# A change to a kernel

A Trainium2 kernel in Tile for eight cores. Each change is traced through the code before it is run; then its result is given, and at the end why.

## The inputs

From the reference program:

~~~python
D_MODEL = 1024
BATCH = 1
SEQ = 512
DEPTH = 1
DEC_BATCH = 1
DEC_SEQ = 512
PAST_LEN = 128
GRID_W = 64
QBLK = 128
D_PLE = 256
EPS = 1e-6
H_A = 4
DH_A = 64
W_A = H_A * 2 * DH_A
H_B = 8
KV_B = 2
REP_B = H_B // KV_B
DH_B = 64
W_B = H_B * DH_B
ROPE_THETA = 10000.0
H_C = 8
DH_C = 64
W_C = H_C * DH_C
NA_ROWS = 8
NA_COLS = 16
T5_BUCKETS = 32
T5_MAX_DIST = 128
IN_SIZES = (
    2 * H_A * DH_A, 2 * H_A * DH_A, W_A, W_A,
    W_B, KV_B * DH_B, KV_B * DH_B, W_B,
    W_C, W_C, W_C, W_C,
    3 * D_MODEL,
)
IN_W = sum(IN_SIZES)
kernel_name = "hybrid_diff_gqa_natten_encoder"
_drawn_inputs = setup_float32
def setup_float32(seed: int = 0) -> dict:
    key = jax.random.key(0)
    ks = jax.random.split(key, 20)
    f32 = jnp.float32
    def nrm(k, shape, scale):
        return jax.random.normal(k, shape, f32) * scale
    return {
        "x_prompt": nrm(ks[0], (BATCH, SEQ, D_MODEL), 1.0),
        "x_sample": nrm(ks[1], (DEC_BATCH, DEC_SEQ, D_MODEL), 1.0),
        "p_prompt": nrm(ks[2], (DEPTH, BATCH, SEQ, D_PLE), 1.0),
        "p_sample": nrm(ks[3], (DEPTH, DEC_BATCH, DEC_SEQ, D_PLE), 1.0),
        "t5_table": nrm(ks[4], (T5_BUCKETS, 2 * H_A), 0.2),
        "pre_norm_g": 1.0 + nrm(ks[5], (DEPTH, D_MODEL), 0.1),
        "w_in": nrm(ks[6], (DEPTH, D_MODEL, IN_W), D_MODEL ** -0.5),
        "lambda_qk": nrm(ks[7], (DEPTH, 4, DH_A), 0.1),
        "subln_g": 1.0 + nrm(ks[8], (DEPTH, 2 * DH_A), 0.1),
        "q_norm_g": 1.0 + nrm(ks[9], (DEPTH, DH_B), 0.1),
        "k_norm_g": 1.0 + nrm(ks[10], (DEPTH, DH_B), 0.1),
        "na_rpb": nrm(ks[11], (DEPTH, H_C, 2 * NA_ROWS - 1, 2 * NA_COLS - 1), 0.2),
        "w_branch_a": nrm(ks[12], (DEPTH, W_A, D_MODEL), W_A ** -0.5),
        "w_branch_b": nrm(ks[13], (DEPTH, W_B, D_MODEL), W_B ** -0.5),
        "w_branch_c": nrm(ks[14], (DEPTH, W_C, D_MODEL), W_C ** -0.5),
        "w_out": nrm(ks[15], (DEPTH, D_MODEL, D_MODEL), D_MODEL ** -0.5),
        "post_norm_g": 1.0 + nrm(ks[16], (DEPTH, D_MODEL), 0.1),
        "w_ple_proj": nrm(ks[17], (DEPTH, D_PLE, D_MODEL), D_PLE ** -0.5),
        "w_ple_gate": nrm(ks[18], (DEPTH, D_MODEL, D_MODEL), D_MODEL ** -0.5),
    }
def setup_float32(seed=0):
    import zlib
    import numpy as np
    out = dict(_drawn_inputs(seed))
    spreads = {}
    factors = {'q_norm_g': 8.0, 'k_norm_g': 8.0, 'na_rpb': 3.795}
    for name, (base, spread) in spreads.items():
        noise = np.random.default_rng([zlib.crc32(name.encode()), seed]).standard_normal(out[name].shape)
        drawn = base * np.exp(spread * noise) if base else spread * noise
        out[name] = __import__('jax').numpy.asarray(drawn.astype(out[name].dtype))
    for name, factor in factors.items():
        out[name] = (out[name] * factor).astype(out[name].dtype)
    return out
def setup_inputs():
    return {k: jnp.asarray(v).astype(jnp.bfloat16) for k, v in setup_float32(0).items()}
~~~

## The kernel

This version passes the check below.

~~~python
import math
import numpy as np
import concourse.bass as bass
from concourse import mybir
from concourse.kernels.custom_comms.operand import DstId, remote_transfer
from concourse.libnrt import PhysicalAddress, get_dma_mask_from_physical, logical_to_physical_core_id
BF = mybir.dt.bfloat16
F32 = mybir.dt.float32
ACTF = mybir.ActivationFunctionType
ALU = mybir.AluOpType
AX = mybir.AxisListType
GROUPS = [list(range(8))]
ENGINES = {
    mybir.EngineType.SP, mybir.EngineType.Pool, mybir.EngineType.PE, mybir.EngineType.DVE, mybir.EngineType.Activation,
}
EPS = 1e-6
NEG = -1e30
def input_shard_spec():
    return {}
def _t5_onehot():
    rel = np.arange(-511, 512)
    nb, max_exact = 16, 8
    ret = np.where(rel > 0, nb, 0)
    n = np.abs(rel)
    nf = np.maximum(n, 1).astype(np.float32)
    large = max_exact + (
        np.log(nf / np.float32(max_exact)) / np.float32(math.log(128 / max_exact)) * np.float32(nb - max_exact)
    ).astype(np.int32)
    large = np.minimum(large, nb - 1)
    bucket = ret + np.where(n < max_exact, n, large)
    oh = np.zeros((32, 1024), np.float32)
    oh[bucket, np.arange(1023)] = 1.0
    return oh
def _rope():
    t = np.arange(512)
    row, col = (t // 64).astype(np.float32), (t % 64).astype(np.float32)
    inv = np.float32(10000.0) ** (-np.arange(16, dtype=np.float32) / np.float32(16))
    ang = np.stack([row[:, None] * inv, col[:, None] * inv], axis=1)
    ang = np.stack([ang, ang], axis=2)
    cos, sin = np.cos(ang), np.sin(ang).copy()
    sin[:, :, 0, :] *= -1.0
    return cos.reshape(512, 64), sin.reshape(512, 64)
LINES = 8
def _route_to_rank0(arm):
    rank = arm.logical % 8
    node = arm.node_id_4 & 1
    first = arm.logical - rank
    target = logical_to_physical_core_id(first, node, trn_type="TRN2")
    legal = get_dma_mask_from_physical(arm.pa.phys, target)
    use = [e for e in range(16) if legal >> e & 1][-LINES:]
    assert len(use) == LINES and target // 8 == arm.pa.phys // 8
    return rank, PhysicalAddress.from_phys(target), sum(1 << e for e in use)
def _np_bf16(a):
    return np.asarray(a).astype(mybir.dt.np(BF))
def kernel(tc, ins, outs):
    nc = tc.nc
    xp, xs = ins["x_prompt"], ins["x_sample"]
    w_in = ins["w_in"]
    pid = nc.partition_id()
    s = pid % 2
    j = pid // 2
    kvg = pid // 4
    ident_d = nc.inline_tensor(_np_bf16(np.eye(128)), name="c_ident")
    oh_d = nc.inline_tensor(_np_bf16(_t5_onehot()), name="c_onehot")
    cos, sin = _rope()
    rope_np = np.stack([cos, sin], axis=1).reshape(4, 128, 2, 64).transpose(1, 2, 0, 3)
    rope_d = nc.inline_tensor(np.ascontiguousarray(rope_np.astype(np.float32)), name="c_rope")
    qc = np.arange(64)
    sc = np.clip(qc - 8, 0, 48)
    ok = (qc[None, :] >= sc[:, None]) & (qc[None, :] < sc[:, None] + 16)
    cm = np.where(ok, 0.0, NEG)[::-1]
    cmask_d = nc.inline_tensor(_np_bf16(np.concatenate([cm, cm], 0)), name="c_cmask")
    scr_a = nc.dram_tensor("scr_a", [2, 1024], BF)
    scr_c = nc.dram_tensor("scr_c", [2, 576], BF)
    zpad_d = nc.inline_tensor(_np_bf16(np.zeros((2, 48))), name="c_zpad")
    zpad2_d = nc.inline_tensor(_np_bf16(np.zeros((2, 63))), name="c_zpad2")
    with (
        tc.sbuf_pool(name="cst", bufs=1) as cp,
        tc.sbuf_pool(name="wrk", bufs=2) as wk,
        tc.psum_pool(name="ps", bufs=2) as ps,
    ):
        warm = cp.tile([128, 1], F32, name="warm")
        nc.vector.memset(warm[:], 0.0)
        nc.scalar.activation(warm[:], warm[:], ACTF.Exp)
        ident = cp.tile([128, 128], BF, name="ident")
        nc.scalar.dma_start(out=ident[:], in_=ident_d[:, :])
        xt = cp.tile([128, 4, 1024], BF, name="xt", tag="s0")
        x_parts = [slice(0, 1), slice(1, 2), slice(2, 4)]
        x_loads = [
            [
                nc.sync.dma_start(
                    out=xt[:, r, :],
                    in_=src[0, r.start * 128:r.stop * 128, :].rearrange("(a p) d -> p a d", p=128), cond=cond,
                ).ins
                for r in x_parts
            ]
            for src, cond in ((xp, s == 0), (xs, s != 0))
        ]
        for first, second in zip(*x_loads):
            tc.declare_no_dep(second, first, reason="only one of the two runs")
        def reads_x(ins, rb):
            for loads in x_loads:
                tc.add_manual_dep(
                    ins, loads[min(rb, 2)].name,
                    mybir.DependencyInfo(mybir.DependencyClass.Sync, mybir.DependencyReason.DATA),
                )
        t5t = cp.tile([32, 2], BF, name="t5t")
        oh = cp.tile([32, 1024], BF, name="oh", tag="thg")
        preg = cp.tile([128, 8], BF, name="preg")
        gq = cp.tile([128, 4, 64], BF, name="gq")
        rope = cp.tile([128, 2, 4, 64], F32, name="rope", tag="mT")
        cmask = cp.tile([128, 64], BF, name="cmask")
        lam_in = cp.tile([128, 4, 64], BF, name="lam_in")
        sgc = cp.tile([128, 1], BF, name="sgc")
        fb = cp.tile([128, 2, 16, 64], BF, name="fb")
        v = cp.tile([128, 4, 5, 66], BF, name="v")
        identf = cp.tile([128, 128], F32, name="identf")
        nhalf = cp.tile([128, 16], F32, name="nhalf")
        preg32 = cp.tile([128, 8], F32, name="preg32")
        tz = cp.tile([128, 2, 896], BF, name="tz")
        relb = cp.tile([2, 1024], BF, name="relb", tag="mtile")
        tcols = [j * 128, 512 + j * 128, 3328 + j * 128, 3840 + j * 128, 1536 + j * 128, 2816 + j * 128, 4864 + j * 128]
        wTall = cp.tile([128, 8, 8, 128], BF, name="wTall", tag="s1")
        wT = [wTall[:, i] for i in range(7)]
        wV = cp.tile([128, 8, 512], BF, name="wV", tag="s2")
        xo = cp.tile([128, 1024], BF, name="xo")
        po = cp.tile([128, 256], BF, name="po")
        def wslice(col, n):
            return w_in[0, :, bass.ds(col, n)].rearrange("(k p) n -> p k n", p=128)
        def ldT(i):
            nc.sync.dma_start(out=wT[i], in_=wslice(tcols[i], 128))
        def rsqrt(out, in_, n):
            nc.gpsimd.tensor_tensor(out=out, in0=in_, in1=nhalf[:, 0:n], op=ALU.pow)
        ssq = cp.tile([128, 8], F32, name="ssq")
        rx = cp.tile([128, 8], F32, name="rx")
        hT = cp.tile([128, 8, 512], BF, name="hT", tag="s3")
        def row_factor(src, i, eng):
            junk = wk.tile([128, 1024], BF, name="junk")
            if eng:
                r = nc.scalar.activation(junk[:], src, ACTF.Square, accum_out=ssq[:, i:i + 1])
            else:
                r = nc.vector.tensor_tensor_reduce(
                    out=junk[:], in0=src, in1=src, scale=1.0, scalar=0.0, op0=ALU.mult, op1=ALU.add,
                    accum_out=ssq[:, i:i + 1],
                )
            if i < 4:
                reads_x(r.ins, i)
        def rsqrt_rows(a, b):
            nc.vector.tensor_scalar(
                out=ssq[:, a:b], in0=ssq[:, a:b], scalar1=1.0 / 1024, scalar2=EPS, op0=ALU.mult, op1=ALU.add
            )
            rsqrt(rx[:, a:b], ssq[:, a:b], b - a)
        flip = [0]
        def evac(out, in_):
            flip[0] ^= 1
            if flip[0]:
                nc.scalar.copy(out=out, in_=in_)
            else:
                nc.vector.tensor_copy(out=out, in_=in_)
        def x_block(rb, act):
            src, dst, rows = xt[:, rb, :], hT, slice(rb * 128, (rb + 1) * 128)
            for kg in range(2):
                tp = ps.tile([128, 4, 128], BF, name="tp0", tag=["tp", "S", "o", "pj"][rb], bufs=2)
                for k in range(4):
                    t = nc.tensor.transpose(tp[:, k, :], src[:, (kg * 4 + k) * 128:(kg * 4 + k + 1) * 128], ident[:])
                    reads_x(t.ins, rb)
                if kg and act:
                    for k in range(4):
                        nc.scalar.activation(
                            dst[:, 4 + k, rows], tp[:, k, :], ACTF.Copy, scale=preg32[:, 4 + k:5 + k]
                        )
                else:
                    nc.vector.tensor_tensor(
                        out=dst[:, kg * 4:kg * 4 + 4, rows], in0=tp[:],
                        in1=preg[:, kg * 4:kg * 4 + 4].unsqueeze(2).to_broadcast([128, 4, 128]), op=ALU.mult,
                    )
        RB = cp.tile([128, 512], F32, name="RB", tag="x1T")
        bqk = cp.tile([128, 4, 192], F32, name="bqk", tag="x1")
        bk, bq = bqk[:, :, 0:64], bqk[:, :, 64:192]
        def token_proj(rb, part):
            p = ps.tile([128, 512], F32, name="pj", bufs=2)
            c = part * 256
            for k in range(8):
                nc.tensor.matmul(
                    p[:, 0:256], lhsT=hT[:, k, rb * 128:(rb + 1) * 128], rhs=wV[:, k, c:c + 256],
                    start=(k == 0), stop=(k == 7),
                )
            if part == 0:
                nc.scalar.activation(bqk[:, rb, :], p[:, 64:256], ACTF.Copy, scale=rx[:, rb:rb + 1])
                nc.vector.tensor_scalar(
                    out=v[:, rb, 2, 0:64], in0=p[:, 0:64], scalar1=rx[:, rb:rb + 1], scalar2=None, op0=ALU.mult
                )
            else:
                pv4 = p[:, 0:256].rearrange("p (g d) -> p g d", d=64)
                nc.scalar.activation(v[:, rb, 0:2, 0:64], pv4[:, 0:2], ACTF.Copy, scale=rx[:, rb:rb + 1])
                nc.vector.tensor_scalar(
                    out=v[:, rb, 3:5, 0:64], in0=pv4[:, 2:4], scalar1=rx[:, rb:rb + 1], scalar2=None, op0=ALU.mult
                )
        def projT(i):
            p = ps.tile([128, 512], F32, name="pj", bufs=2)
            for k in range(8):
                nc.tensor.matmul(p[:], lhsT=wT[i][:, k, :], rhs=hT[:, k, :], start=(k == 0), stop=(k == 7))
            return p
        def proj_halves(i, then):
            p = ps.tile([128, 512], F32, name="pj", bufs=2)
            for k in range(8):
                nc.tensor.matmul(p[:], lhsT=wT[i][:, k, :], rhs=hT[:, k, :], start=(k == 0), stop=(k == 7))
                if k == 3:
                    yield
            then(p)
            yield
        def evac_qk(p, scale, name, rev=0):
            t = cp.tile([128, 512], BF, name=name)
            o, a, r = t[:], p[:], RB[:]
            if rev:
                o, a, r = (z.rearrange("p (a b) -> p a b", b=rev) for z in (o, a, r))
                o = o[:, :, ::-1]
            nc.vector.scalar_tensor_tensor(out=o, in0=a, scalar=scale, in1=r, op0=ALU.mult, op1=ALU.mult)
            return t
        ysend = [cp.tile([128, 512], BF, name=f"ysend{b}") for b in range(3)]
        yrecv = [cp.tile([128, 8, 64], BF, name=f"yrecv{b}") for b in range(3)]
        gT = [None] * 3
        def gate(b, p):
            gx = wk.tile([128, 512], BF, name="gx")
            nc.vector.tensor_tensor(out=gx[:], in0=p[:], in1=RB[:], op=ALU.mult)
            th = wk.tile([128, 512], BF, name="th")
            nc.scalar.activation(th[:], gx[:], ACTF.Tanh, scale=0.5)
            g = cp.tile([128, 512], BF, name=f"gT{b}")
            nc.vector.scalar_tensor_tensor(out=g[:], in0=th[:], scalar=1.0, in1=gx[:], op0=ALU.add, op1=ALU.mult)
            if b == 0:
                nc.vector.tensor_scalar(out=g[:], in0=g[:], scalar1=sg4[:], scalar2=None, op0=ALU.mult)
            gT[b] = g
        with tc.manual_schedule(engines=ENGINES):
            nc.vector.memset(nhalf[:], -0.5)
            with nc.allow_non_contiguous_dma(reason="small"):
                nc.gpsimd.dma_start(out=preg[:], in_=ins["pre_norm_g"][0, :].rearrange("(k p) -> p k", p=128))
                nc.gpsimd.dma_start(out=t5t[:], in_=ins["t5_table"][:, bass.ds(j * 2, 2)])
            nc.scalar.dma_start(out=oh[:], in_=oh_d[:, :])
            nc.gpsimd.dma_start(
                out=scr_c[:, 48:513],
                in_=ins["na_rpb"][0, bass.ds(j * 2, 2), :, :].rearrange("h a b -> h (a b)"),
            )
            nc.scalar.dma_start(out=scr_c[:, 0:48], in_=zpad_d[:, :])
            nc.gpsimd.dma_start(out=scr_c[:, 513:576], in_=zpad2_d[:, :])
            nc.scalar.dma_start(out=gq[:, 0, :], in_=ins["q_norm_g"][0, :].partition_broadcast(128))
            nc.gpsimd.dma_start(out=gq[:, 2, :], in_=ins["k_norm_g"][0, :].partition_broadcast(128))
            nc.gpsimd.dma_start(out=cmask[:], in_=cmask_d[:, :])
            nc.gpsimd.dma_start(out=lam_in[:], in_=ins["lambda_qk"][0, :, :].partition_broadcast(128))
            with nc.allow_non_contiguous_dma(reason="small"):
                nc.gpsimd.dma_start(out=sgc[:], in_=ins["subln_g"][0, :].unsqueeze(1))
            nc.gpsimd.tensor_copy(out=identf[:], in_=ident[:])
            for a in range(2):
                nc.gpsimd.memset(fb[:, :, 15 * a:15 * a + 1, :], 0.0)
            nc.gpsimd.memset(v[:, :, 0:2, 64:66], 1.0)
            nc.gpsimd.memset(v[:, :, 2:5, 64:66], 2.0)
            nc.sync.dma_start(out=wV[:, :, 64:128], in_=wslice(2560 + kvg * 64, 64))
            nc.sync.dma_start(out=wV[:, :, 128:256], in_=wslice(2048 + j * 128, 128))
            nc.sync.dma_start(out=wV[:, :, 0:64], in_=wslice(2688 + kvg * 64, 64))
            nc.sync.dma_start(out=rope[:], in_=rope_d[:, :, :, :])
            for a in range(2):
                for h in range(2):
                    nc.sync.dma_start(
                        out=fb[a * 64:(a + 1) * 64, h, a:a + 15, :],
                        in_=bass.AP(scr_c, h * 576, [[1, 64], [31, 15], [1, 64]]),
                    )
            ldT(0)
            ldT(1)
            nc.vector.tensor_copy(out=preg32[:], in_=preg[:])
            gsw = gq[:].rearrange("p (i c) (a h f) -> p i c a h f", c=2, a=2, h=2)
            for i in range(2):
                for hh in range(2):
                    nc.gpsimd.tensor_copy(out=gsw[:, i, 1, :, hh, :], in_=gsw[:, i, 0, :, 1 - hh, :])
            for rb in range(4):
                x_block(rb, rb < 3)
            row_factor(xt[:, 0, :], 0, False)
            row_factor(xt[:, 1, :], 1, True)
            rsqrt_rows(0, 2)
            row_factor(xt[:, 2, :], 2, True)
            row_factor(xt[:, 3, :], 3, False)
            rsqrt_rows(2, 4)
            tabq = cp.tile([128, 2, 4, 2, 64], F32, name="tabq", tag="wpe")
            tabk = cp.tile([128, 2, 4, 64], F32, name="tabk")
            for c in range(2):
                nc.gpsimd.tensor_tensor(
                    out=tabk[:, c], in0=rope[:, c], in1=gq[:, 2 + c, :].unsqueeze(1).to_broadcast([128, 4, 64]),
                    op=ALU.mult,
                )
                for h in range(2):
                    nc.vector.scalar_tensor_tensor(
                        out=tabq[:, c, :, h, :], in0=rope[:, c], scalar=0.125,
                        in1=gq[:, c, :].unsqueeze(1).to_broadcast([128, 4, 64]), op0=ALU.mult, op1=ALU.mult,
                    )
            sqk = cp.tile([128, 4, 3], F32, name="sqk")
            rqk = cp.tile([128, 4, 3], F32, name="rqk")
            sq = cp.tile([128, 4, 192], F32, name="sq", tag="pe")
            k32 = cp.tile([128, 4, 64], F32, name="k32", tag="rpk")
            k2 = cp.tile([128, 4, 64], F32, name="k2", tag="rp2")
            q32 = cp.tile([128, 4, 128], F32, name="q32", tag="wg5")
            q2 = cp.tile([128, 4, 128], F32, name="q2", tag="wg4")
            def rope_swap(eng, out, x, tab, rb):
                xv = x[:, rb].rearrange("p (g h f) -> p g h f", h=2, f=16)
                sv = tab[:, rb].rearrange("p (g h f) -> p g h f", h=2, f=16)
                tv = out[:, rb].rearrange("p (g h f) -> p g h f", h=2, f=16)
                for hh in range(2):
                    eng.tensor_tensor(out=tv[:, :, hh, :], in0=xv[:, :, 1 - hh, :], in1=sv[:, :, hh, :], op=ALU.mult)
            tq = [tabq[:, c].rearrange("p a h d -> p a (h d)") for c in range(2)]
            for rb in range(4):
                token_proj(rb, 0)
                nc.scalar.activation(sq[:, rb, :], bqk[:, rb, :], ACTF.Square)
                rope_swap(nc.gpsimd, k2, bk, tabk[:, 1], rb)
                nc.vector.reduce_sum(
                    out=sqk[:, rb, :], in_=sq[:, rb, :].rearrange("p (h d) -> p h d", d=64), axis=AX.X
                )
                rope_swap(nc.vector if rb % 2 else nc.gpsimd, q2, bq, tq[1], rb)
                if rb % 2:
                    sl = slice(rb - 1, rb + 1)
                    nc.vector.tensor_scalar(
                        out=sqk[:, sl], in0=sqk[:, sl], scalar1=1.0 / 64, scalar2=EPS, op0=ALU.mult, op1=ALU.add
                    )
                    rsqrt(
                        rqk[:, sl].rearrange("p a b -> p (a b)"), sqk[:, sl].rearrange("p a b -> p (a b)"), 6
                    )
                if rb == 1:
                    nc.vector.tensor_tensor(out=q32[:, 0:2], in0=bq[:, 0:2], in1=tq[0][:, 0:2], op=ALU.mult)
            nc.vector.tensor_tensor(out=k32[:], in0=bk, in1=tabk[:, 0], op=ALU.mult)
            nc.vector.tensor_tensor(out=k32[:], in0=k32[:], in1=k2[:], op=ALU.add)
            nc.vector.tensor_tensor(out=q32[:, 2:4], in0=bq[:, 2:4], in1=tq[0][:, 2:4], op=ALU.mult)
            nc.vector.tensor_tensor(out=q32[:], in0=q32[:], in1=q2[:], op=ALU.add)
            rps = ps.tile([128, 512], F32, name="pj", bufs=2)
            for rb in range(4):
                nc.tensor.matmul(
                    rps[:, rb * 128:(rb + 1) * 128], lhsT=rx[:, rb:rb + 1].to_broadcast([128, 128]), rhs=identf[:],
                    start=True, stop=True,
                )
            nc.scalar.copy(out=RB[:], in_=rps[:])
            relp = [ps.tile([2, 512], F32, name="S", bufs=2) for _ in range(2)]
            for c in range(2):
                nc.tensor.matmul(relp[c][:], lhsT=t5t[:], rhs=oh[:, c * 512:(c + 1) * 512], start=True, stop=True)
                nc.scalar.copy(out=relb[:, c * 512:(c + 1) * 512], in_=relp[c][:])
            nc.sync.dma_start(out=wV[:, :, 256:384], in_=wslice(1024 + j * 128, 128))
            nc.sync.dma_start(out=wV[:, :, 384:512], in_=wslice(4352 + j * 128, 128))
            ldT(5)
            ldT(4)
            nc.sync.dma_start(out=scr_a[:, :], in_=relb[:])
            pq = projT(0)
            pk = projT(1)
            kn = cp.tile([128, 4, 2, 64], BF, name="kn")
            nc.vector.tensor_tensor(out=k32[:], in0=k32[:], in1=rqk[:, :, 0:1].to_broadcast([128, 4, 64]), op=ALU.mult)
            nc.scalar.copy(out=kn[:, :, 0, :], in_=k32[:])
            qn = [cp.tile([128, 4, 2, 64], BF, name=f"qn{h}", tag=f"yo{h}") for h in range(2)]
            for h in range(2):
                for dd in range(2):
                    nc.vector.tensor_tensor(
                        out=qn[h][:, :, dd, :], in0=q32[:, :, h * 64:(h + 1) * 64],
                        in1=rqk[:, :, 1 + h:2 + h].to_broadcast([128, 4, 64]), op=ALU.mult,
                    )
                if h == 0:
                    nc.vector.tensor_tensor(out=kn[:, :, 1, :], in0=k32[:], in1=kn[:, :, 0, :], op=ALU.subtract)
            aqT = evac_qk(pq, 0.125, "aqT", 128)
            akT = evac_qk(pk, 1.0, "akT")
            def tok2T(src, name):
                tp = ps.tile([128, 4, 128], BF, name="tp", bufs=2)
                for rb in range(4):
                    nc.tensor.transpose(tp[:, rb, :], src[:, rb].rearrange("p h d -> p (h d)"), ident[:])
                t = cp.tile([128, 512], BF, name=name)
                nc.scalar.copy(out=t[:], in_=tp[:].rearrange("p a d -> p (a d)"))
                return t
            bkT = tok2T(kn, "bkT")
            bqT = [tok2T(qn[h], f"bqT{h}") for h in range(2)]
        tc.no_sync_barrier()
        wg = [cp.tile([128, 8, 512], BF, name=f"wg{c}", tag="s0" if c == 0 else f"wg{c}") for c in range(6)]
        wb = cp.tile([128, 12, 1024], BF, name="wb")
        with tc.manual_schedule(engines={mybir.EngineType.SP, mybir.EngineType.Pool}):
            for i in (2, 3, 6):
                ldT(i)
            for h, (xx, pp) in enumerate([(xp, ins["p_prompt"]), (xs, ins["p_sample"])]):
                nc.sync.dma_start(out=xo[h * 64:(h + 1) * 64, :], in_=xx[0, bass.ds(pid * 64, 64), :])
                nc.sync.dma_start(out=po[h * 64:(h + 1) * 64, :], in_=pp[0, 0, bass.ds(pid * 64, 64), :])
            nc.sync.dma_start(out=tz[:], in_=bass.AP(scr_a, 0, [[1, 128], [1024, 2], [1, 896]]))
            big = []
            def load(out, in_):
                big.append(nc.sync.dma_start(out=out, in_=in_).ins)
                if len(big) > 2:
                    tc.add_manual_dep(
                        big[-1], big[-3].name,
                        mybir.DependencyInfo(mybir.DependencyClass.Sync, mybir.DependencyReason.DATA),
                    )
            for c in (1, 2, 3, 4, 5, 0):
                load(wg[c][:], w_in[0, :, 5376 + c * 512:5376 + (c + 1) * 512].rearrange("(k p) n -> p k n", p=128))
            for b in (1, 0, 2):
                load(
                    wb[:, 4 * b:4 * b + 4, :],
                    ins[f"w_branch_{'abc'[b]}"][0, :, :].rearrange("(k p) n -> p k n", p=128),
                )
            lprod = cp.tile([128, 2, 64], F32, name="lprod")
            lamv = lam_in[:].rearrange("p (a b) d -> p a b d", a=2)
            nc.gpsimd.tensor_tensor(out=lprod[:], in0=lamv[:, :, 0, :], in1=lamv[:, :, 1, :], op=ALU.mult)
            lsum = cp.tile([128, 2], F32, name="lsum")
            nc.vector.reduce_sum(out=lsum[:], in_=lprod[:], axis=AX.X)
            lexp = cp.tile([128, 2], F32, name="lexp")
            nc.scalar.activation(lexp[:], lsum[:], ACTF.Exp)
            nlam = cp.tile([128, 1], F32, name="nlam")
            nc.vector.scalar_tensor_tensor(
                out=nlam[:], in0=lexp[:, 1:2], scalar=-0.2, in1=lexp[:, 0:1], op0=ALU.add, op1=ALU.subtract
            )
            sg4 = cp.tile([128, 1], F32, name="sg4")
            nc.vector.tensor_scalar(out=sg4[:], in0=sgc[:], scalar1=0.4, scalar2=None, op0=ALU.mult)
            for h in range(2):
                nc.gpsimd.tensor_tensor(
                    out=fb[:, h], in0=fb[:, h], in1=cmask[:].unsqueeze(1).to_broadcast([128, 16, 64]), op=ALU.add
                )
            def softmax(S, bias_ap, total=None):
                nmx = wk.tile([128, 1], F32, name="nmx", bufs=6)
                P = wk.tile([128, 512], BF, name="P", bufs=4)
                if bias_ap is not None:
                    t = wk.tile([128, 512], F32, name="t", tag="t", bufs=3)
                    nc.vector.tensor_tensor_reduce(
                        out=t[:], in0=S[:], in1=bias_ap, scale=-1.0, scalar=3.0e38, op0=ALU.add, op1=ALU.min,
                        accum_out=nmx[:],
                    )
                    nc.scalar.activation(P[:], t[:], ACTF.Exp, bias=nmx[:], scale=-1.0, accum_out=total)
                else:
                    nc.vector.tensor_reduce(out=nmx[:], in_=S[:], axis=AX.X, op=ALU.max, negate=True)
                    nc.scalar.activation(P[:], S[:], ACTF.Exp, bias=nmx[:], scale=1.0)
                return P
            def transposed(P):
                tp = ps.tile([128, 4, 128], BF, name="tp", bufs=2)
                for kb in range(4):
                    nc.tensor.transpose(tp[:, kb, :], P[:, kb * 128:(kb + 1) * 128], ident[:])
                PT = wk.tile([128, 4, 128], BF, name="PT", bufs=3)
                nc.vector.tensor_copy(out=PT[:], in_=tp[:])
                return PT
            def pv(PT, v, n):
                o = ps.tile([128, 512], F32, name="o", bufs=2)
                for kb in range(4):
                    nc.tensor.matmul(o[:, 0:n], lhsT=PT[:, kb, :], rhs=v(kb), start=(kb == 0), stop=(kb == 3))
                return o
            def finish(b, qb, yn):
                rev = [128, 128, 64][b]
                def rows(ap):
                    ap = ap.rearrange("p (a r) -> p a r", r=rev)
                    return ap if b == 1 else ap[:, :, ::-1]
                tp = ps.tile([128, 4, 128], BF, name="tp", bufs=2)
                nc.tensor.transpose(tp[:, 0, :], yn[:], ident[:])
                nc.vector.tensor_tensor(
                    out=rows(ysend[b][:, qb * 128:(qb + 1) * 128]), in0=tp[:, 0, :].rearrange("p (a r) -> p a r", r=rev),
                    in1=rows(gT[b][:, qb * 128:(qb + 1) * 128]), op=ALU.mult,
                )
            def exchange(cc, b):
                inc = cc.remote_dma_broadcast_einops(
                    yrecv[b][:], ysend[b][:], remote_sem=cc.sems[b], rearrange="R p (S r) -> S p R r", sizes={"r": 64}
                )
                cc.wait_inc(cc.sems[b], inc, acquire=[yrecv[b][:]])
            class TileA:
                def __init__(self, qb, m):
                    self.qb, self.m = qb, m
                def scores(self):
                    m, qb = self.m, self.qb
                    S = ps.tile([128, 512], F32, name="S", bufs=2)
                    i = nc.tensor.matmul(
                        S[:], lhsT=aqT[m * 64:(m + 1) * 64, qb * 128:(qb + 1) * 128], rhs=akT[m * 64:(m + 1) * 64, :],
                        start=True, stop=True,
                    )
                    off = 384 - 128 * qb
                    self.l = wk.tile([128, 1], F32, name="rl", bufs=6)
                    self.P = softmax(S, tz[:, m, off:off + 512], self.l[:])
                    heads_a[qb, m] = self
                    return i
                def turn(self):
                    if self.m == 0:
                        return
                    first = heads_a[self.qb, 0]
                    c = wk.tile([128, 1], F32, name="c")
                    nc.vector.reciprocal(out=c[:], in_=self.l[:])
                    nc.vector.scalar_tensor_tensor(
                        out=c[:], in0=c[:], scalar=first.l[:], in1=nlam[:], op0=ALU.mult, op1=ALU.mult
                    )
                    both = wk.tile([128, 512], BF, name="both")
                    nc.vector.scalar_tensor_tensor(
                        out=both[:], in0=self.P[:], scalar=c[:], in1=first.P[:], op0=ALU.mult, op1=ALU.add
                    )
                    self.PT = transposed(both)
                def values(self):
                    if self.m == 0:
                        return
                    o = pv(self.PT, lambda kb: v[:, kb, 0:2, 0:64], 128)
                    rl = wk.tile([128, 1], F32, name="rl", bufs=6)
                    nc.vector.reciprocal(out=rl[:], in_=heads_a[self.qb, 0].l[:])
                    y = wk.tile([128, 128], F32, name="y")
                    nc.scalar.activation(y[:], o[:, 0:128], ACTF.Copy, scale=rl[:])
                    ss = wk.tile([128, 1], F32, name="ss")
                    junk = wk.tile([128, 128], F32, name="junk2")
                    nc.vector.tensor_tensor_reduce(
                        out=junk[:], in0=y[:], in1=y[:], scale=1.0, scalar=0.0, op0=ALU.mult, op1=ALU.add,
                        accum_out=ss[:],
                    )
                    nc.vector.tensor_scalar(
                        out=ss[:], in0=ss[:], scalar1=1.0 / 128, scalar2=EPS, op0=ALU.mult, op1=ALU.add
                    )
                    r = wk.tile([128, 1], F32, name="r")
                    rsqrt(r[:], ss[:], 1)
                    yn = wk.tile([128, 128], BF, name="yn")
                    nc.vector.tensor_scalar(out=yn[:], in0=y[:], scalar1=r[:], scalar2=None, op0=ALU.mult)
                    return lambda: finish(0, self.qb, yn)
            class TileBC:
                def __init__(self, b, qb, h, qk, vv, bias):
                    self.a = (b, qb, h, qk, vv, bias)
                def scores(self):
                    b, qb, h, qk, vv, bias = self.a
                    S = ps.tile([128, 512], F32, name="S", bufs=2)
                    ql, kr = qk(h)
                    i = nc.tensor.matmul(S[:], lhsT=ql[:, qb * 128:(qb + 1) * 128], rhs=kr, start=True, stop=True)
                    self.P = softmax(S, bias(h, qb))
                    return i
                def turn(self):
                    self.PT = transposed(self.P)
                def values(self):
                    b, qb, h, qk, vv, bias = self.a
                    o = pv(self.PT, lambda kb: vv(h, kb), 65)
                    if h == 0:
                        heads_bc[b, qb] = wk.tile([128, 128], BF, name="yn")
                    yn = heads_bc[b, qb]
                    rl = wk.tile([128, 1], F32, name="rl", bufs=6)
                    nc.vector.reciprocal(out=rl[:], in_=o[:, 64:65])
                    nc.scalar.activation(yn[:, h * 64:(h + 1) * 64], o[:, 0:64], ACTF.Copy, scale=rl[:])
                    if h == 1:
                        return lambda: finish(b, qb, yn)
            heads_a, heads_bc, late = {}, {}, {}
            tiles = [
                TileBC(1, qb, h, lambda h: (bqT[h][:], bkT[:]), lambda h, kb: v[:, kb, 2, 0:65], lambda h, qb: None)
                for qb in range(4) for h in range(2)
            ]
            tiles += [TileA(qb, m) for qb in range(4) for m in range(2)]
            tiles += [
                TileBC(
                    2, qb, h, lambda h: (late["cqT"][h * 64:(h + 1) * 64, :], late["ckT"][h * 64:(h + 1) * 64, :]),
                    lambda h, kb: v[:, kb, 3 + h, 0:65],
                    lambda h, qb: fb[:, h, 7 - 2 * qb:15 - 2 * qb, :].rearrange("p a k -> p (a k)"),
                )
                for qb in range(4) for h in range(2)
            ]
            thg = cp.tile([128, 6, 512], BF, name="thg")
            hTo = cp.tile([128, 8, 128], BF, name="hTo")
            pT = cp.tile([128, 2, 128], BF, name="pT")
            rxh = cp.tile([128, 1], F32, name="rxh")
            xoT = cp.tile([128, 8, 128], BF, name="xoT")
            def own_rows():
                row_factor(xo[:], 4, True)
                rsqrt_rows(4, 5)
                nc.vector.tensor_scalar(out=rxh[:], in0=rx[:, 4:5], scalar1=0.5, scalar2=None, op0=ALU.mult)
                for kg in range(2):
                    tp = ps.tile([128, 4, 128], BF, name="tp", bufs=2)
                    for k in range(4):
                        nc.tensor.transpose(tp[:, k, :], xo[:, (kg * 4 + k) * 128:(kg * 4 + k + 1) * 128], ident[:])
                    nc.vector.tensor_tensor(
                        out=hTo[:, kg * 4:kg * 4 + 4, :], in0=tp[:],
                        in1=preg[:, kg * 4:kg * 4 + 4].unsqueeze(2).to_broadcast([128, 4, 128]), op=ALU.mult,
                    )
                    nc.scalar.copy(out=xoT[:, kg * 4:kg * 4 + 4, :], in_=tp[:])
                tp = ps.tile([128, 4, 128], BF, name="tp", bufs=2)
                for k in range(2):
                    nc.tensor.transpose(tp[:, k, :], po[:, k * 128:(k + 1) * 128], ident[:])
                nc.vector.tensor_copy(out=pT[:], in_=tp[:, 0:2, :])
            def own_gate(c):
                p = ps.tile([128, 512], F32, name="pj", bufs=2)
                for k in range(8):
                    nc.tensor.matmul(p[:], lhsT=hTo[:, k, :], rhs=wg[c][:, k, :], start=(k == 0), stop=(k == 7))
                    if k == 3:
                        yield
                nc.scalar.activation(thg[:, c, :], p[:], ACTF.Tanh, scale=rxh[:])
                yield
            def last_loads():
                late["wpe"] = wpe = cp.tile([128, 2, 1024], BF, name="wpe")
                load(wpe[:], ins["w_ple_proj"][0, :, :].rearrange("(k p) n -> p k n", p=128))
                late["wo"] = wo = cp.tile([128, 8, 1024], BF, name="wo", tag="s1")
                for i in range(2):
                    load(
                        wo[:, 4 * i:4 * i + 4, :],
                        ins["w_out"][0, i * 512:(i + 1) * 512, :].rearrange("(k p) n -> p k n", p=128),
                    )
                late["pgb"] = pgb = cp.tile([128, 1024], BF, name="pgb", tag="rp2")
                load(pgb[:], ins["post_norm_g"][0, :].partition_broadcast(128))
                late["wpg"] = [cp.tile([128, 4, 1024], BF, name=f"wpg{i}", tag=f"s{2 + i}") for i in range(2)]
                for i in range(2):
                    load(
                        late["wpg"][i][:],
                        ins["w_ple_gate"][0, i * 512:(i + 1) * 512, :].rearrange("(k p) n -> p k n", p=128),
                    )
            def ple(c):
                if c == 0:
                    late["pe"] = cp.tile([128, 1024], BF, name="pe")
                p = ps.tile([128, 512], F32, name="pj", bufs=2)
                for k in range(2):
                    nc.tensor.matmul(
                        p[:], lhsT=pT[:, k, :], rhs=late["wpe"][:, k, c * 512:(c + 1) * 512], start=(k == 0), stop=(k == 1)
                    )
                if c == 0:
                    late["xope"] = cp.tile([128, 1024], F32, name="xope", tag="wg4")
                sl = slice(c * 512, (c + 1) * 512)
                nc.scalar.activation(late["pe"][:, sl], p[:], ACTF.Copy, scale=0.5)
                nc.vector.scalar_tensor_tensor(
                    out=late["xope"][:, sl], in0=p[:], scalar=0.5, in1=xo[:, sl], op0=ALU.mult, op1=ALU.add
                )
            def own_x(c):
                if c == 0:
                    late["ax"] = cp.tile([128, 1024], F32, name="ax", tag="wg3")
                p = ps.tile([128, 512], F32, name="pj", bufs=2)
                for k in range(8):
                    nc.tensor.matmul(
                        p[:], lhsT=xoT[:, k, :], rhs=late["wpg"][k // 4][:, k % 4, c * 512:(c + 1) * 512],
                        start=(k == 0), stop=(k == 7),
                    )
                    if k == 3:
                        yield
                nc.scalar.copy(out=late["ax"][:, c * 512:(c + 1) * 512], in_=p[:])
                yield
            prs = {}
            def branch(b, c):
                p = ps.tile([128, 512], F32, name="pj", bufs=2)
                for k in range(4):
                    nc.tensor.matmul(
                        p[:], lhsT=yrecv[b][:, 2 * k:2 * k + 2, :].rearrange("p a r -> p (a r)"),
                        rhs=wb[:, 4 * b + k, c * 512:(c + 1) * 512], start=(k == 0), stop=(k == 3),
                    )
                prs[b, c] = pr = wk.tile([128, 512], BF, name="pr", bufs=6)
                nc.vector.scalar_tensor_tensor(
                    out=pr[:], in0=thg[:, 2 * b + c, :], scalar=1.0, in1=p[:], op0=ALU.add, op1=ALU.mult
                )
            def branch_sum(c):
                prs["s", c] = a2 = wk.tile([128, 512], BF, name="a2")
                nc.vector.tensor_tensor(out=a2[:], in0=prs[0, c][:], in1=prs[1, c][:], op=ALU.add)
            def once(*fs):
                for f in fs:
                    f()
                yield
            def put(name, f):
                return lambda p: late.__setitem__(name, f(p))
            gates = [proj_halves(4 + b, lambda p, b=b: gate(b, p)) for b in range(3)]
            av = [once(lambda rb=rb: token_proj(rb, 1)) for rb in range(4)]
            fill = [[av[0]]]
            cq = proj_halves(2, put("cqT", lambda p: evac_qk(p, 0.125, "cqT", 64)))
            ck = proj_halves(3, put("ckT", lambda p: evac_qk(p, 1.0, "ckT")))
            own = [own_gate(c) for c in range(6)]
            fill += [[cq, av[1]], [cq], [ck, av[2]], [ck], [once(own_rows), gates[0]], [gates[0], av[3]], [gates[2]]]
            fill += [[gates[2], once(last_loads)]]
            for c in (1, 2, 3, 4, 5, 0):
                fill += [[own[c]], [own[c]]]
            ax = [own_x(c) for c in range(2)]
            fill += [[once(lambda: ple(0), lambda: ple(1), lambda: branch(1, 0))], [once(lambda: branch(1, 1)), ax[0]]]
            fill += [[ax[0], once(lambda: branch(0, 0), lambda: branch_sum(0))]]
            with tc.collective(replica_groups=GROUPS, shared_outs=[y[:] for y in yrecv], sems=3) as cc:
                ahead = [tiles[0].scores(), tiles[1].scores()]
                for _ in gates[1]:
                    pass
                tiles[0].turn()
                done = {}
                def complete(i):
                    if done.get(i):
                        done[i]()
                    for last, b in ((15, 1), (15, 0), (23, 2)):
                        if i == last:
                            exchange(cc, b)
                for i, t in enumerate(tiles):
                    if i + 2 < len(tiles):
                        ahead.append(tiles[i + 2].scores())
                    if i + 1 < len(tiles):
                        tiles[i + 1].turn()
                    complete(i - 1)
                    done[i] = t.values()
                    for g in fill[i]:
                        with tc.issue_after(ahead[min(i + 2, 23)].ins):
                            next(g)
                complete(23)
            branch(0, 1)
            branch_sum(1)
            for _ in ax[1]:
                pass
            wo, wpg, pgb, pe, xope, axs = (late[n] for n in ("wo", "wpg", "pgb", "pe", "xope", "ax"))
            every = [cp.tile([128, 2, 8, 256], BF, name=f"every{c}", tag=f"wg{c + 1}") for c in range(2)]
            with tc.collective(replica_groups=GROUPS, shared_outs=[e[:] for e in every], sems=4, stream="out") as cc:
                mtile = cp.tile([128, 1024], BF, name="mtile")
                mT = cp.tile([128, 8, 128], BF, name="mT")
                zg = cp.tile([128, 1024], BF, name="zg", tag="x1")
                zT = cp.tile([128, 8, 128], BF, name="zT", tag="x1T")
                def transpose_half(src, dst, c, act):
                    tp = ps.tile([128, 4, 128], BF, name="tp", bufs=2)
                    for k in range(4):
                        nc.tensor.transpose(tp[:, k, :], src[:, (c * 4 + k) * 128:(c * 4 + k + 1) * 128], ident[:])
                    (nc.scalar.copy if act else nc.vector.tensor_copy)(out=dst[:, c * 4:c * 4 + 4, :], in_=tp[:])
                halves = [slice(0, 512), slice(512, 1024)]
                for c in range(2):
                    branch(2, c)
                    nc.vector.tensor_tensor(out=mtile[:, halves[c]], in0=prs["s", c][:], in1=prs[2, c][:], op=ALU.add)
                for c in range(2):
                    transpose_half(mtile, mT, c, True)
                zp = [ps.tile([128, 512], F32, name="S", bufs=2) for _ in range(2)]
                for kg in range(2):
                    for c in range(2):
                        for k in range(4 * kg, 4 * kg + 4):
                            nc.tensor.matmul(
                                zp[c][:], lhsT=mT[:, k, :], rhs=wo[:, k, halves[c]], start=(k == 0), stop=(k == 7)
                            )
                zs = cp.tile([128, 2], F32, name="zs")
                for c in range(2):
                    nc.vector.tensor_tensor(out=zg[:, halves[c]], in0=zp[c][:], in1=pgb[:, halves[c]], op=ALU.mult)
                    transpose_half(zg, zT, c, c == 0)
                    junk = wk.tile([128, 512], BF, name="junk3", tag="junk")
                    nc.scalar.activation(junk[:], zp[c][:], ACTF.Square, accum_out=zs[:, c:c + 1])
                zt = cp.tile([128, 1], F32, name="zt")
                nc.vector.tensor_tensor(out=zt[:], in0=zs[:, 0:1], in1=zs[:, 1:2], op=ALU.add)
                nc.vector.tensor_scalar(
                    out=zt[:], in0=zt[:], scalar1=1.0 / 1024, scalar2=4 * EPS, op0=ALU.mult, op1=ALU.add
                )
                zr = cp.tile([128, 1], F32, name="zr")
                rsqrt(zr[:], zt[:], 1)
                bp = [ps.tile([128, 512], F32, name="bp", tag="pj" if i < 2 else "o", bufs=2) for i in range(4)]
                for i, ks in ((0, (0, 4)), (1, (0, 4)), (0, (4, 8)), (1, (4, 8)), (2, (0, 8)), (3, (0, 8))):
                    for k in range(*ks):
                        nc.tensor.matmul(
                            bp[i][:, 0:256], lhsT=zT[:, k, :], rhs=wpg[k // 4][:, k % 4, i * 256:(i + 1) * 256],
                            start=(k == 0), stop=(k == 7),
                        )
                x1pe = cp.tile([128, 1024], BF, name="x1pe", tag="wg5")
                yos, ths = [], []
                def out_gate(i):
                    sl = slice(i * 256, (i + 1) * 256)
                    l = wk.tile([128, 256], F32, name="gl", tag="gx")
                    nc.vector.scalar_tensor_tensor(
                        out=l[:], in0=bp[i][:, 0:256], scalar=zr[:], in1=axs[:, sl], op0=ALU.mult, op1=ALU.add
                    )
                    ths.append(wk.tile([128, 256], BF, name="gth", tag="th"))
                    nc.scalar.activation(ths[i][:], l[:], ACTF.Tanh, scale=0.5)
                def out_row(i):
                    sl = slice(i * 256, (i + 1) * 256)
                    nc.vector.scalar_tensor_tensor(
                        out=x1pe[:, sl], in0=zg[:, sl], scalar=zr[:], in1=xope[:, sl], op0=ALU.mult, op1=ALU.add
                    )
                def out_sum(i):
                    sl = slice(i * 256, (i + 1) * 256)
                    u = wk.tile([128, 256], BF, name="gu", tag="a2")
                    nc.vector.tensor_tensor(out=u[:], in0=ths[i][:], in1=pe[:, sl], op=ALU.mult)
                    yo = cp.tile([128, 256], BF, name=f"yo_{i}", tag=f"yo{i}")
                    nc.vector.tensor_tensor(out=yo[:], in0=u[:], in1=x1pe[:, sl], op=ALU.add)
                    yos.append(yo)
                out_row(0)
                for i in range(4):
                    out_gate(i)
                    if i < 3:
                        out_row(i + 1)
                    if i:
                        out_sum(i - 1)
                out_sum(3)
                for arm in tc.SwitchCoreId([mybir.EngineType.Pool], n=256):
                    rank, at, mask = _route_to_rank0(arm)
                    for i in range(4):
                        cc.remote_dma_fused([
                            remote_transfer(
                                dst_ids=[DstId(rid=at.rid, pnc=at.pnc)], dma_engine_mask=mask,
                                remote_sem=cc.sems[i].sem, src=yos[i][:], dst=every[i // 2][:, i % 2, rank, :],
                            )
                        ])
                    if rank == 0:
                        for i in range(4):
                            cc.wait_inc(cc.sems[i], 8 * LINES, acquire=[every[i // 2][:, i % 2]])
                for i in range(4):
                    c, q = divmod(i, 2)
                    sl = slice(i * 256, (i + 1) * 256)
                    for si in range(2):
                        nc.sync.dma_start(
                            out=outs[si][0, :, sl].rearrange("(r p) d -> p r d", p=64),
                            in_=every[c][si * 64:(si + 1) * 64, q, :, :], cond=(pid == 0),
                        )
~~~

## The check

Each version is built for the chip and then run in the instruction-level simulator with its race detector on. The run must end, and the outputs must be finite and agree with the reference within bounds. A version can fail by a data race, a semaphore race, a deadlock, NaN or inf, wrong values, a read of memory that it has not written, or a refusal by the build. The simulator fills memory that was never written with NaN and refuses most reads of bytes that still belong to an earlier tile. Tile gives a tile its slot at its first write; tiles of one tag take their slots in the order in which the code first writes them, while other ready work may be reordered; a deadlock over slots is found when the kernel is built. The race detector takes semaphore waits and drains, with what follows from them, as order. Queue order serves between TensorE's matmuls and transposes, except in the row-tile case below; on another engine it does not order a compute instruction's write after an earlier compute instruction's read, whatever the distance. It also counts as data races, when nothing orders them, two engines on one PSUM bank and 32-partition quadrant, reads included; two matmuls from different row tiles of one tiling mode into one bank and quadrant; and two Pool instructions in which different Q7 cores both read or both write the same 16 partitions, the cores being counted from each operand's start partition. A wait on an engine's compute instruction covers its earlier compute instructions. Most reads of SBUF or PSUM bytes last written under another tensor's name are refused, padding included.

## Change 1, to the kernel above

~~~diff
--- before.py
+++ after.py
@@ -572,6 +572,12 @@
             def last_loads():
                 late["wpe"] = wpe = cp.tile([128, 2, 1024], BF, name="wpe")
                 load(wpe[:], ins["w_ple_proj"][0, :, :].rearrange("(k p) n -> p k n", p=128))
+                late["wpg"] = [cp.tile([128, 4, 1024], BF, name=f"wpg{i}", tag=f"s{2 + i}") for i in range(2)]
+                for i in range(2):
+                    load(
+                        late["wpg"][i][:],
+                        ins["w_ple_gate"][0, i * 512:(i + 1) * 512, :].rearrange("(k p) n -> p k n", p=128),
+                    )
                 late["wo"] = wo = cp.tile([128, 8, 1024], BF, name="wo", tag="s1")
                 for i in range(2):
                     load(
@@ -580,12 +586,6 @@
                     )
                 late["pgb"] = pgb = cp.tile([128, 1024], BF, name="pgb", tag="rp2")
                 load(pgb[:], ins["post_norm_g"][0, :].partition_broadcast(128))
-                late["wpg"] = [cp.tile([128, 4, 1024], BF, name=f"wpg{i}", tag=f"s{2 + i}") for i in range(2)]
-                for i in range(2):
-                    load(
-                        late["wpg"][i][:],
-                        ins["w_ple_gate"][0, i * 512:(i + 1) * 512, :].rearrange("(k p) n -> p k n", p=128),
-                    )
             def ple(c):
                 if c == 0:
                     late["pe"] = cp.tile([128, 1024], BF, name="pe")
@@ -636,18 +636,19 @@
             def put(name, f):
                 return lambda p: late.__setitem__(name, f(p))
             gates = [proj_halves(4 + b, lambda p, b=b: gate(b, p)) for b in range(3)]
-            av = [once(lambda rb=rb: token_proj(rb, 1)) for rb in range(4)]
-            fill = [[av[0]]]
             cq = proj_halves(2, put("cqT", lambda p: evac_qk(p, 0.125, "cqT", 64)))
             ck = proj_halves(3, put("ckT", lambda p: evac_qk(p, 1.0, "ckT")))
             own = [own_gate(c) for c in range(6)]
-            fill += [[cq, av[1]], [cq], [ck, av[2]], [ck], [once(own_rows), gates[0]], [gates[0], av[3]], [gates[2]]]
-            fill += [[gates[2], once(last_loads)]]
-            for c in (1, 2, 3, 4, 5, 0):
-                fill += [[own[c]], [own[c]]]
+            av = [once(lambda rb=rb: token_proj(rb, 1)) for rb in range(4)]
             ax = [own_x(c) for c in range(2)]
-            fill += [[once(lambda: ple(0), lambda: ple(1), lambda: branch(1, 0))], [once(lambda: branch(1, 1)), ax[0]]]
-            fill += [[ax[0], once(lambda: branch(0, 0), lambda: branch_sum(0))]]
+            br = {(b, c): once(lambda b=b, c=c: branch(b, c)) for b in range(2) for c in range(2)}
+            fill = [
+                [av[0]], [cq, av[1]], [cq], [ck, av[2]], [ck], [once(own_rows), gates[0]], [gates[0], av[3]], [gates[2]],
+                [gates[2], once(last_loads)],
+                [own[1]], [own[1]], [own[2]], [own[2]], [own[3]], [own[3]], [own[4]],
+                [own[4], br[1, 0]], [br[1, 1]], [own[5], once(lambda: ple(0), lambda: ple(1))], [own[5], br[0, 0]],
+                [own[0], once(lambda: branch_sum(0))], [own[0], br[0, 1]], [once(lambda: branch_sum(1)), ax[0]], [ax[0]],
+            ]
             with tc.collective(replica_groups=GROUPS, shared_outs=[y[:] for y in yrecv], sems=3) as cc:
                 ahead = [tiles[0].scores(), tiles[1].scores()]
                 for _ in gates[1]:
@@ -657,7 +658,7 @@
                 def complete(i):
                     if done.get(i):
                         done[i]()
-                    for last, b in ((15, 1), (15, 0), (23, 2)):
+                    for last, b in ((13, 1), (15, 0), (23, 2)):
                         if i == last:
                             exchange(cc, b)
                 for i, t in enumerate(tiles):
@@ -671,8 +672,6 @@
                         with tc.issue_after(ahead[min(i + 2, 23)].ins):
                             next(g)
                 complete(23)
-            branch(0, 1)
-            branch_sum(1)
             for _ in ax[1]:
                 pass
             wo, wpg, pgb, pe, xope, axs = (late[n] for n in ("wo", "wpg", "pgb", "pe", "xope", "ax"))
~~~

### Trace

1. The hunks, in the diff's order.
 - `last_loads`: the two `wpg` tiles (tags `s2`, `s3`) and their loads move ahead of `wo` (tag `s1`) and `pgb` (tag `rp2`).
 - Fill list: `av`, `ax` and a new dictionary `br` of four one-shot `branch(b, c)` generators, b in 0 and 1. The 24 slots are rewritten: it moves `own_gate` slots, `ple`, the `branch` calls and `branch_sum`. Touched, among others: `thg`, `yrecv[0..1]`, `pr`, `a2`, PSUM tag `pj`, and tags `wg4`, `wg5`.
 - `complete`: `exchange(cc, 1)` fires at last == 13 instead of 15 (semaphore `cc.sems[1]`, `yrecv[1]`).
 - After the collective: `branch(0, 1)` and `branch_sum(1)` go away; the fill list now holds them.

2. Does the load order break a slot? `wpg0` takes `s2`, held by `wV`; `wpg1` takes `s3`, held by `hT`; `wo` takes `s1`, held by `wTall`. The last reader of `wV` is `token_proj(3, 1)`, which is `av[3]` in fill[6]. The last readers of `hT` and `wTall` are the matmuls of `gates[2]`, whose second half is the first entry of fill[8], ahead of `once(last_loads)` in that same slot. All three releases therefore depend on instructions written before the loads. SP runs in written order, and none of those readers waits for a later SP load: `cq`, `ck`, `gates` and `av` read weights loaded long before. The chain `big[-1]` on `big[-3]` still points backwards. The first read of `wpg` is `ax[0]` in fill[22] and of `wo` is after the loop. No cycle follows.

3. The new fill list numbered: 0 `av0`; 1 `cq, av1`; 2 `cq`; 3 `ck, av2`; 4 `ck`; 5 `own_rows, gates0`; 6 `gates0, av3`; 7 `gates2`; 8 `gates2, last_loads`; 9, 10 `own1`; 11, 12 `own2`; 13, 14 `own3`; 15 `own4`; 16 `own4, br[1,0]`; 17 `br[1,1]`; 18 `own5, ple`; 19 `own5, br[0,0]`; 20 `own0, branch_sum(0)`; 21 `own0, br[0,1]`; 22 `branch_sum(1), ax0`; 23 `ax0`. That is 24 slots for 24 tiles, so `fill[i]` never runs out. Each two-step generator in the list appears exactly twice, each `once` exactly once, and `ax[1]` is drained after the loop.

4. Is the earlier exchange legal? Tiles 0 to 7 are branch 1, tiles 8 to 15 branch 0. `complete(7)` runs `finish(1, 3, yn)` in trip 8, the last write of `ysend[1]`. `complete(13)` runs in trip 14, so the send reads finished rows. Trip 16 runs `complete(15)` with `exchange(cc, 0)`. The first read of `yrecv[1]` is `branch(1, 0)` in trip 16, after its `wait_inc` in trip 14; `yrecv[0]` is first read in trip 19, after trip 16. The semaphores are distinct (`cc.sems[b]`). If the wait sits in the Pool queue, the `rsqrt` of tile 15 stands behind it, but every core sends its branch 1 rows before that point, so no core needs that `rsqrt` to satisfy the wait. The suspicion of a hang closes there; which queue carries the wait is not printed.

5. Do the shared `wg` slots hold? `xope` (tag `wg4`) is first written by `ple(0)` in fill[18]; `wg[4]` is last read by the second half of `own4` in fill[16]. `ax` (tag `wg3`) is written in fill[23]; `wg[3]` is last read in fill[14]. `wpe` was loaded from fill[8]. Closed.

6. PSUM tag `pj`, two slots: in fill[18] `own5` holds one tile half accumulated while `ple(0)` and `ple(1)` each need one. Can `ple(1)` wait for ever? `ple(0)` is evacuated by its ACT and DVE instructions and frees its slot. Even if `ple(1)` had to take the slot of `own5`, the remaining `own5` matmuls need only `hTo`, `wg[5]` and the scores of tile 21 through `issue_after`, none of which reads `ple(1)`. Other TensorE work may be reordered, so no slot cycle shows. In the other slots at most one open tile plus one one-shot is live.

7. `pr` has six buffers: (1,0), (1,1), (0,0), (0,1), (2,0), (2,1) are six writes, so none is reused. `a2` has two: `branch_sum(0)` and `branch_sum(1)`; the later `gu` tiles wait for `mtile`'s reads. `branch_sum(0)` in fill[20] needs `prs[0, 0]` (19) and `prs[1, 0]` (16): both keys exist. `branch_sum(1)` in 22 needs `prs[0, 1]` (21) and `prs[1, 1]` (17): both exist.

8. Does every `branch` find its gate? It reads `in0=thg[:, 2 * b + c, :]`, and `own_gate(c)` writes `thg[:, c, :]` only in its second step, by `nc.scalar.activation(thg[:, c, :], p[:], ACTF.Tanh, scale=rxh[:])`.
 - `branch(1, 0)`, fill[16], reads `thg[:, 2]`, written in fill[12].
 - `branch(1, 1)`, fill[17], reads `thg[:, 3]`, written in fill[14].
 - `branch(0, 0)`, fill[19], reads `thg[:, 0]`, written by `own0`, whose second step is in fill[21].
 - `branch(0, 1)`, fill[21], reads `thg[:, 1]`, written in fill[10].
 - Branch 2, after the loop, reads `thg[:, 4]` and `thg[:, 5]`, written in fill[16] and fill[19].
 The third line is out of order: the read precedes the write by two trips. Before the change `own[0]` ended in fill[20] and `branch(0, 0)` came in fill[23].

9. Could anything else have filled `thg[:, 0]`, or could scheduling put the write first? The only writer of that column is `own_gate(0)`. Tile takes dependencies from the order in which the code accesses the tile: a read written before a write becomes write-after-read, so the activation is held until the DVE instruction of `branch(0, 0)` has finished. Reordering cannot repair it. The tile as a whole already has its slot, from the write of `thg[:, 1]` in fill[10].

10. What do those bytes hold? `oh = cp.tile([32, 1024], BF, name="oh", tag="thg")` shares the slot: on partitions 0 to 31 it covers bytes 0 to 2047, and `thg[:, 0]` is bytes 0 to 1023 at the slot's start. On those partitions the read meets bytes of the earlier tile `oh`, which the simulator refuses. On partitions 32 to 127 nothing printed wrote that range under `thg`. So the DVE `scalar_tensor_tensor` of `branch(0, 0)` reads one range that belongs to another tile and one that is unwritten.

11. Weighing. The load order, exchange and slot changes close by steps 2 and 4 to 7. The reading of `thg[:, 0]` two trips before `own_gate(0)` writes it is certain on every core and every schedule. It is met at that instruction, before any NaN could travel to an output. Forecast: a refused read of memory that still holds another tile's data or was never written.

Verdict before the run: it reads memory that it has not written, or goes out of bounds (chance of passing: 3 in 100).

### Result

The version read memory that it had not written, or went out of bounds.

~~~text
concourse.bass_interp.WorkerFailure: Worker process crashed during simulation: 3 (exit code 1)
Worker 3 raised RuntimeError: Attempt to read data for sbuf tensor thg_457 (id: 72) accessed memory that's potentially conflicting with
- oh_123 (line 108, id: 10)
~~~

## Trying a fix

Steps 8 to 10 found this fault. The message's `thg_457` (id 72) is `thg`, refused on worker 3 over bytes of `oh_123` (id 10), the tag's earlier tile. The repair finishes `own[0]` before `br[0, 0]`; `own[5]`, needed only after the loop, can take the later slots.

~~~diff
--- before.py
+++ after.py
@@ -647,6 +647,6 @@
                 [gates[2], once(last_loads)],
                 [own[1]], [own[1]], [own[2]], [own[2]], [own[3]], [own[3]], [own[4]],
-                [own[4], br[1, 0]], [br[1, 1]], [own[5], once(lambda: ple(0), lambda: ple(1))], [own[5], br[0, 0]],
-                [own[0], once(lambda: branch_sum(0))], [own[0], br[0, 1]], [once(lambda: branch_sum(1)), ax[0]], [ax[0]],
+                [own[4], br[1, 0]], [br[1, 1]], [own[0], once(lambda: ple(0), lambda: ple(1))], [own[0], br[0, 0]],
+                [own[5], once(lambda: branch_sum(0))], [own[5], br[0, 1]], [once(lambda: branch_sum(1)), ax[0]], [ax[0]],
             ]
             with tc.collective(replica_groups=GROUPS, shared_outs=[y[:] for y in yrecv], sems=3) as cc:
~~~

`own[0]` now writes `thg[:, 0]` in fill[19] before `br[0, 0]` reads it in the same list; `thg[:, 5]` is written in fill[21], before branch 2. There are still 24 slots and two steps per gate. `wg[5]` is freed before `x1pe`. The remaining risk is a fault hidden so far, in the `pj` slots of `ple` beside an open gate or in the earlier exchange; neither shows one. Chance of passing: 90 in 100.

The patched version passed the check.

The run confirms the cure: every gate column is now written before `branch` reads it, and the earlier exchange and new load order stay. It did not test those hunks alone, and the patched version was not run on a chip. `own[0]` starts in fill[18] instead of fill[20], while `wg[0]` is still loaded after `wg[5]`; its matmuls wait for that load, so the load order changes no value.

## Why change 1 failed

The deciding rule comes from the check's statement: most reads of bytes that still belong to an earlier tile are refused, and this DVE read is one. Tile takes dependencies from code order, so it cannot move the write of this column, which stands later in the code, ahead of this read.

In the original kernel the order of the list protected the column: `own[0]` ended in fill[20] and `branch(0, 0)` stood in fill[23].

A chip would give wrong outputs too: by the code, the gate would be multiplied in from stale bytes (not run).

The trace in hindsight. Steps 8 to 10 decided it, and they hold: the column-by-column match, the ruling out of a rescue by reordering, and the earlier tile in the slot.

Step 4 rested partly on a guess, "If the wait sits in the Pool queue". By the tools' source, `cc.wait_inc` as called here executes nothing and holds no engine; this core's later reads and writes of `yrecv[b]` wait for the count. The failing version was built, and a deadlock over slots is found at the build, so the slot doubts on the load order and on `pj` were already settled for it. The patched version keeps `((13, 1), (15, 0), (23, 2))` and the new `last_loads` order, and it passed.

To carry over. When a change moves consumers earlier in a hand-ordered fill list, match each column read with the slot of the step that writes it, column by column. A tile that already has its slot may still hold an earlier tile's bytes in the columns not yet written.
